# A change to a kernel

A Trainium2 kernel in raw Bass. Each change is traced through the code before it is run; then its result is given, and at the end why.

## The inputs

From the reference program:

~~~python
D_MODEL = 1024
BATCH = 1
SEQ = 512
DEPTH = 2
HEAD_DIM = 64
BLOCK = 128
A_Q_HEADS = 8
A_KV_HEADS = 2
A_WINDOW = 128
B_Q_HEADS = 8
B_KV_HEADS = 2
CMP_LEN = 32
CMP_STRIDE = 16
CMP_HIDDEN = 128
SLC_LEN = 64
N_SLC = 16
N_LOCAL_SLC = 2
B_WINDOW = 512
D_FF = 2816
CONV_WIDTH = 3
ROPE_THETA = 10000.0
EPS = 1e-6
TINY = 1e-30
A_WIDTH = A_Q_HEADS * HEAD_DIM
A_KV_WIDTH = A_KV_HEADS * HEAD_DIM
B_WIDTH = B_Q_HEADS * HEAD_DIM
B_KV_WIDTH = B_KV_HEADS * HEAD_DIM
N_NSA_GATES = 3 * B_Q_HEADS
IN_SIZES = (A_WIDTH, A_KV_WIDTH, A_KV_WIDTH,
            B_WIDTH, B_KV_WIDTH, B_KV_WIDTH, B_KV_WIDTH, B_KV_WIDTH, B_KV_WIDTH, B_KV_WIDTH,
            N_NSA_GATES, D_MODEL, D_MODEL)
IN_COLS = sum(IN_SIZES)
N_A_LAYERS = DEPTH // 2
N_B_LAYERS = DEPTH - N_A_LAYERS
DN_HEADS = 8
DN_HEAD_DIM = D_MODEL // DN_HEADS
DN_WIDTH = DN_HEADS * DN_HEAD_DIM
CONV_K = 4
DN_CHUNK = 64
DA_HEADS = 8
DA_HEAD_DIM = D_MODEL // (2 * DA_HEADS)
DA_V_DIM = 2 * DA_HEAD_DIM
Q_BLOCK = 128
def setup_inputs(seed=0):
    out = dict(first_inputs(seed))
    for name, value in second_inputs(seed + 1).items():
        if name != "x":
            out[name + "_2"] = value
    return out
def setup_inputs(seed=0):
    import zlib
    import numpy as np
    out = dict(_drawn_inputs(seed))
    spreads = {}
    factors = {'cmp_b1': 3.075,
     'ffn_conv_b': 3.242,
     'a_norm_w_2': 6.255,
     'b_lambda_2': 7.12,
     'b_subln_w_2': 6.424}
    for name, (base, spread) in spreads.items():
        noise = np.random.default_rng([zlib.crc32(name.encode()), seed]).standard_normal(out[name].shape)
        drawn = base * np.exp(spread * noise) if base else spread * noise
        out[name] = __import__('jax').numpy.asarray(drawn.astype(out[name].dtype))
    for name, factor in factors.items():
        out[name] = (out[name] * factor).astype(out[name].dtype)
    return out
~~~

## The kernel

This version passes the check below. Parts that the changes do not touch are left out, as marked.

~~~python
from contextlib import ExitStack, contextmanager
import math
import numpy as np
import concourse.bass as bass
from concourse import mybir
F32 = mybir.dt.float32
I32 = mybir.dt.int32
U32 = mybir.dt.uint32
F32R = mybir.dt.float32r
ALU = mybir.AluOpType
ACT = mybir.ActivationFunctionType
AX = mybir.AxisListType.X
P = 128
T = 512
NT = T // P
D = 1024
KD = D // P
LAYERS = 2
HD = 64
# ... lines 20 to 23 left out
NC = 31
# ... lines 25 to 28 left out
ALPHA = (2 * LAYERS) ** 0.25
SCALE = HD ** -0.5
KC, VC, QA, KA, QB, KS, KW, NFM = 0, 1, 2, 6, 7, 11, 12, 13
# ... lines 32 to 69 left out
class Sequence:
    def __init__(self, eng, settled, old, new, *channels):
        self.eng, self.settled, self.old, self.new = eng, settled, old, new
# ... lines 73 to 79 left out
    def step(self, mark=None, ch=None, inc=1):
        ch = ch or self.chief
        self.n[ch] = self.n.get(ch, 0) + inc
        if mark:
            self.new.marks[self.tag + mark] = {ch: (self.n[ch], [name for name, _ in self.loops])}
        return inc
# ... lines 86 to 88 left out
    def value(self, ch, n, loops, back=None):
# ... lines 90 to 105 left out
    def at(self, mark, of=None, back=None, first=False):
        counts = self.old.marks.get(self.tag + mark) or self.old.marks.get(mark)
        if counts is None:
            return 1
        ch = of or next(iter(counts))
        n, loops = counts[ch]
        return self.value(ch, n, [] if first else loops, back)
    def so_far(self, ch=None):
        ch = ch or self.chief
        return self.value(ch, self.n[ch], [name for name, _ in self.loops])
    def following(self, ch, plus=1):
# ... lines 117 to 134 left out
        self.new.count[name] = count
        for ch, n in self.n.items():
# ... lines 137 to 139 left out
    def count_of(self, tile, low, high):
        self.eng.sem_inc(self.settled, 1)
        return self.eng.value_load(tile, min_val=low, max_val=high)
def build(nc, ins, out, old, new):
    ctx = ExitStack()
    with ctx:
        def sb(name, shape, dt=F32):
            return ctx.enter_context(nc.sbuf_tensor(name, shape, dt))
        def semaphore(name):
            return ctx.enter_context(nc.semaphore(name))
        pe_done, act_done, dve_done, pool_done = (semaphore(n) for n in ("pe_done", "act_done", "dve_done", "pool_done"))
        slot_used = semaphore("slot_used")
        weights_cast, weights_split = semaphore("weights_cast"), semaphore("weights_split")
        settled = semaphore("settled")
        const_in, positions_in, gains_in, small_in, result_out = (
            semaphore(n) for n in ("const_in", "positions_in", "gains_in", "small_in", "result_out"))
        x_in = [semaphore(f"x_in{k}") for k in range(KD)]
# ... lines 157 to 162 stand in the diff
         hidden_turned, hidden_high, hidden_low, output_out, gather_number, scatter_number) = (
            [semaphore(f"{n}{m}") for m in range(2)]
# ... lines 165 to 167 left out
        psum = ctx.enter_context(nc.psum_tensor("psum", [P, 8, 512], F32))
        const = sb("const", [P, CC_COLS])
        def cc(name):
            return const[:, CC[name][0]:CC[name][1]]
        ident, ones, perm = cc("ident"), cc("ones"), cc("perm")
# ... lines 173 to 180 left out
        conv = sm("conv").rearrange("p (t c) -> p t c", c=4)
        router = s2("router").rearrange("p (l k c) -> p l k c", l=2, c=36)
# ... lines 183 to 189 stand in the diff
            .rearrange("p (a c) -> p a c", a=R)
        x = sb("x", [P, KD, T])
# ... lines 192 to 194 left out
        def rounded(name, part):
            tiles, cols = part.shape[1:]
            twin = nc.alloc_sbuf_tensor_at(name, [P, tiles * cols], F32R, offset=arena_start + 4 * part.offset)
            return twin.rearrange("p (a c) -> p a c", a=tiles)
        used = [0]
        def take(*dims):
            n = int(np.prod(dims))
            start = used[0]
            used[0] += -(-n // 8) * 8
            assert used[0] <= ARENA, used[0]
            part = arena[:, start:start + n]
            if len(dims) > 1:
                letters = "abcd"[:len(dims)]
                part = part.rearrange(f"p ({' '.join(letters)}) -> p {' '.join(letters)}",
                                      **dict(zip(letters, dims)))
            return part
# ... lines 211 to 216 left out
        sq = sigb
# ... lines 218 to 266 left out
        sq2 = qkvz[:, 0:KD * T].rearrange("p (a t) -> p a t", t=T)
# ... lines 268 to 293 left out
        eg_b, beta_b, rs2, total2 = tg_b[0], tg_b[1], K0_b, M_b[0]
# ... lines 295 to 314 left out
        sq3 = take(KD, T)
# ... lines 316 to 323 left out
        rs3 = take(T)
# ... lines 325 to 327 left out
        sq3_r, xlow3_r = (rounded(n, v) for n, v in (
            ("sq3_r", sq3), ("xlow3_r", xlow3)))
        kda_r, oda_r = ([rounded(f"{name}_r{k}", part[:, k:k + 1])[:, 0] for k in range(KD)]
                        for name, part in (("kda", kda), ("oda", oda)))
        wo2_high = two_highs("wo2_high", sq3[:, 0:4])
# ... lines 333 to 344 stand in the diff
        idx = take(JOBS)
        jobs = take(JOBS)
# ... lines 347 to 353 stand in the diff
        rnd = take(4)
        xg = take(D)
# ... lines 356 to 359 left out
        ym = take(D)
        ew_r, ehigh_r = ([rounded(f"{name}_r{p}", part[:, p:p + 1])[:, 0] for p in range(SLOTS_JOB)]
                         for name, part in (("ew", ew), ("ehigh", ehigh)))
        first_rows = [rounded(n, v) for n, v in (
            ("first_rows_high", place_hot), ("first_rows_low", ym.rearrange("p (k c) -> p k c", c=P)))]
# ... lines 365 to 368 left out
        hd = {m: nc.dram_tensor(f"rows_in_{m}", (T, D), F32, kind="Internal").ap() for m in ("m0", "m1")}
# ... lines 370 to 381 left out
        FIRST_HEADS = 3
# ... lines 383 to 394 left out
        def width(p):
# ... lines 396 to 398 left out
        def _(sp):
# ... lines 400 to 424 left out
            def fill_experts(m):
# ... lines 426 to 436 left out
                first = expert(0)
# ... lines 438 to 441 left out
                with sp.Fori(0, last) as i:
                    here, ahead = expert(i), expert(i + 1)
                    for t in range(SLOTS_JOB):
                        sp.wait_ge(expert_used[m], i * SLOTS_JOB + (9 + t))
                        load((8 + t) % SLOTS_JOB, up_rows(ahead, t) if t < KD else down_rows(here, t - KD))
                final = expert(last)
                for f in range(4):
                    sp.wait_ge(expert_used[m], last * SLOTS_JOB + (9 + f))
# ... lines 450 to 452 left out
            sp.wait_ge(dve_done, seq.at("L0.down.g"))
            sp.dma_start(small[:, apart:SM_COLS], ins["small"][1][:, apart:SM_COLS]) \
                .then_inc(small_in, seq.step("L1.small", ch="dma_small", inc=16))
            fill(change, FIRST_SLOTS // R + 1)
            sp.wait_ge(dve_done, seq.at("L1.n4.t7"))
            sp.dma_start(small[:, 0:S2_COLS], ins["small2"]) \
                .then_inc(small_in, seq.step("small2", ch="dma_small", inc=16))
            at_stream = FIRST_SLOTS // R + 1
            for m, before in ((0, 40 // R - 1), (1, 32 // R)):
                fill(at_stream, at_stream + before)
# ... lines 463 to 469 stand in the diff
        def _(pool):
            seq = Sequence(pool, settled, old, new, "pool", "dma_g0", "dma_g1", "dma_y0", "dma_y1")
            pool.sem_inc(pool_done, seq.step(inc=16))
            for i in range(2):
                pool.dma_start(scratch[:, i, :], ins["ids"]).then_inc(rows_gathered[i], seq.step(ch=f"dma_g{i}", inc=16))
                pool.dma_start(scratch[:, 2 + i, :], ins["ids"]) \
                    .then_inc(rows_scattered[i], seq.step(ch=f"dma_y{i}", inc=16))
# ... lines 477 to 540 left out
            def at(table):
                return bass.IndirectOffsetOnAxis(ap=table, axis=0)
# ... lines 543 to 596 left out
        def _(pe):
# ... lines 598 to 668 left out
                            mm.then_inc(slot_used, seq.step(f"{stage}.t{i}", ch="slot"))
# ... lines 670 to 676 stand in the diff
                        for t in range(NT):
# ... lines 678 to 683 stand in the diff
                    mm.then_inc(slot_used, seq.step(f"{stage}.s{s}", ch="slot"))
                    if between:
                        between(s)
            def sums_in_parts(stage, acc, src, apart, bank=7):
                for n, k in enumerate(apart[:-1]):
                    pe.wait_ge(act_done, seq.at(f"{stage}.sq{k}"))
                    pe.matmul(psum[:, bank, :], ones, src[:, k, :], start=(n == 0), stop=False)
                pe.wait_ge(dve_done, seq.at(f"{stage}.acc"))
                pe.matmul(psum[:, bank, :], ones, acc, start=(len(apart) == 1), stop=False)
                pe.wait_ge(act_done, seq.at(f"{stage}.sq{apart[-1]}"))
                pe.matmul(psum[:, bank, :], ones, src[:, apart[-1], :], start=False, stop=True) \
                    .then_inc(pe_done, seq.step(f"{stage}.ss"))
            def added_sums(stage, acc, bank=7, done="ss", pre="acc"):
# ... lines 697 to 707 stand in the diff
            for l in range(LAYERS):
              with seq.layer(l):
# ... lines 710 to 725 left out
                for kv in range(2):
                    pe.wait_ge(dve_done, seq.at(f"fm.d{10 + kv}"))
                    pe.wait_ge(dve_done, seq.at(f"cmp.b{kv}"))
                    for s in range(2):
                        w = slot().rearrange("p (l c) -> p l c", c=P)
                        for i in range(8):
                            two = 8 * s + i
# ... lines 733 to 775 left out
                def turn(p):
# ... lines 777 to 779 left out
                    for g in range(2):
                        src = pbuf[:, 2 * (p % 2) + g, :]
# ... lines 782 to 788 left out
                def weigh(p):
                    j, kind, qt, kts = CHAIN[p]
                    cols_out = slice(0, P) if kind == "A" else slice(P, 2 * P)
                    first, last = kind in ("A", "cmp"), kind in ("A", "win")
# ... lines 793 to 857 left out
                if l == LAYERS - 1:
                    for _ in range(PAD):
                        pe.matmul(psum[:, 7, 0:2], ident, slot()[:, 0:2], start=True, stop=True) \
                            .then_inc(slot_used, seq.step(ch="slot"))
                idle_products(3, 7)
            def layer_norm_sums(stage, sq, acc=None, banks=(7, 6)):
                if acc is not None:
                    pe.wait_ge(dve_done, seq.at(f"{stage}.acc"))
                    pe.matmul(psum[:, banks[0], :], ones, acc, start=True, stop=False)
                    pe.wait_ge(dve_done, seq.at(f"{stage}.r{KD - 1}"))
# ... lines 868 to 876 stand in the diff
                      30: (dve_done, "d7.X6"), 31: (dve_done, "d7.lt")}
# ... lines 878 to 888 left out
            def norm_sum(m):
                pe.wait_ge(act_done, seq.at(f"nq{m}.sq"))
# ... lines 891 to 1061 left out
            layer_norm_sums("l0", sq2, total2, (7, 1))
            def experts(m, xsrc):
                stage, rs_ = {"m0": ("l0", rs2), "m1": ("l1", rs3)}[m]
                w = router[:, int(m[1])]
# ... lines 1066 to 1075 stand in the diff
                        for t in range(NT):
# ... lines 1077 to 1082 stand in the diff
                    if i == 0:
                        for k in range(4):
# ... lines 1085 to 1089 left out
                    for k in range(4):
                        mm = pe.transpose(psum[:, 4 + i % 4, k * P:(k + 1) * P],
                                          x[:, 4 * half + k, t * P:(t + 1) * P], ident)
# ... lines 1093 to 1171 left out
                pe.wait_ge(hidden_low[mi], n)
                pe.wait_ge(output_out[mi], n)
# ... lines 1174 to 1204 stand in the diff
                hd_, qt = u // 4, u % 4
                if qt == 0:
# ... lines 1207 to 1214 left out
            for r in range(2 * FIRST_HEADS):
# ... lines 1216 to 1219 left out
                if r == 0:
                    pe.wait_ge(act_done, seq.at("vda0.out"))
# ... lines 1222 to 1272 left out
            done = 0
# ... lines 1274 to 1317 left out
            pe.sem_inc(settled, 1)
# ... lines 1319 to 1328 left out
            layer_norm_sums("l1", sq3, total3)
# ... lines 1330 to 1336 stand in the diff
                act.sem_inc(output_out[mi], 1)
# ... lines 1338 to 1343 left out
            def cast_weights(passed_over=0):
                r, value = seq.arrival("stream_act")
                act.wait_ge(slot_in[r], value)
                act.wait_ge(slot_used, seq.following("stream_act", -1 - passed_over))
                act.activation(highs[:, r % HIGHS, :], ring[:, r, :], ACT.Copy) \
                    .then_inc(weights_cast, seq.step(ch="cast"))
                seq.step(ch="stream_act")
            def high(stage, k, dst, src):
                act.wait_ge(dve_done, seq.at(f"{stage}.h{k}"))
                act.activation(dst[:, k, :], src[:, k, :], ACT.Copy) \
                    .then_inc(act_done, seq.step(f"{stage}.hi{k}"))
# ... lines 1355 to 1358 left out
            def logs_and_exponentials():
                act.preload_act_table_set("natural_log_exp_and_others")
# ... lines 1361 to 1382 left out
            for l in range(LAYERS):
              with seq.layer(l):
# ... lines 1385 to 1418 left out
                for kv in range(2):
                    act.wait_ge(slot_used, seq.at(f"cmp.u{kv}"))
                    act.activation(hid[:, kv, :], psum[:, 1 + kv, 0:2 * NC], ACT.Gelu_apprx_tanh,
                                        bias=sm("b1")[:, kv:kv + 1]).then_inc(act_done, seq.step(f"cmp.hid{kv}"))
# ... lines 1423 to 1431 left out
                def exps(p):
# ... lines 1433 to 1436 left out
                    for g in range(2):
# ... lines 1438 to 1441 left out
                        act.activation(pbuf[:, u, 0:width(p)], psum[:, u, 0:width(p)], ACT.Exp, bias=c[:, 1, :],
                                       scale=SCALE, accum_out=c[:, 2, :]).then_inc(act_done, seq.step(f"h{p}.e"))
                def evict(p):
                    two = slice(2 * (p % 2), 2 * (p % 2) + 2)
# ... lines 1446 to 1448 left out
                    if CHAIN[p][1] == "cmp":
                        dst, src = ptbuf[0:NC, two, 0:P], psum[0:NC, 4:6, 0:P]
                    else:
                        dst, src = ptbuf[:, two, 0:width(p)], psum[:, 4:6, 0:width(p)]
# ... lines 1453 to 1462 left out
                for t in (3, 0, 1, 2):
                    act.activation(values[:, :, t, :], psum[:, 4 + t, 0:3 * P].rearrange("p (b c) -> p b c", b=3), ACT.Copy,
                                   scale=token_rs[:, t:t + 1]).then_inc(act_done, seq.step())
# ... lines 1466 to 1553 left out
                for c in (7, 0, 1, 2, 3, 4, 5, 6):
# ... lines 1555 to 1558 left out
                    act.activation(sq[:, c, :], psum[:, c, :], ACT.Square) \
                        .then_inc(act_done, seq.step(f"n4.sq{c}"))
                if l + 1 == LAYERS:
# ... lines 1562 to 1570 stand in the diff
                    act.activation(sq_[:, k, :], x[:, k, :], ACT.Square) \
                        .then_inc(act_done, seq.step(f"{stage}.sq{k}"))
                act.wait_ge(pe_done, seq.at(f"{stage}.ss"))
                act.activation(rs_, psum[:, banks[1], :], ACT.Ln, bias=cc("lneps"), scale=1.0 / D) \
                    .then_inc(act_done, seq.step())
                act.wait_ge(act_done, seq.so_far())
                act.activation(rs_, rs_, ACT.Exp, scale=-0.5).then_inc(act_done, seq.step(f"{stage}.rs"))
                for k in range(KD):
                    if k == 4 and stage in ROUTED:
                        act.wait_ge(pe_done, seq.at(f"{ROUTED[stage]}.rc"))
                        act.activation(s2("ab")[:, 0:NT + 36], psum[:, 5, 0:NT + 36], ACT.Copy)                             .then_inc(act_done, seq.step(f"{stage}.rc"))
# ... lines 1582 to 1591 stand in the diff
            def decay_terms():
                act.wait_ge(small_in, seq.at("small2"))
# ... lines 1594 to 1598 left out
                act.activation(sc[:, 3, 0:8], s2("alog"), ACT.Exp).then_inc(act_done, seq.step())
                act.wait_ge(dve_done, seq.at("ab.abs"))
                act.activation(sc[:, 2, :], sc[:, 1, :], ACT.Exp, scale=-1.0).then_inc(act_done, seq.step())
                act.wait_ge(act_done, seq.so_far())
                act.activation(sc[:, 2, :], sc[:, 2, :], ACT.Ln, bias=cc("one")).then_inc(act_done, seq.step("ab.sp"))
            act.wait_ge(dve_done, seq.at("dn.zeros"))
            def dn_out(n):
                act.wait_ge(slot_used, seq.at(f"dn.t{n}"))
                if n >= 24:
                    act.activation(z_of(n - 24), psum[:, DN_BANK[n], :], ACT.Copy).then_inc(act_done, seq.step(f"dn.d{n}"))
# ... lines 1609 to 1639 left out
            for n in range(24):
# ... lines 1641 to 1647 left out
                if n >= 6 and n % 6 < 2:
                    first = 4 * (n // 6 - 1) + 2 * (n % 6)
# ... lines 1650 to 1756 left out
            def experts(m, which):
# ... lines 1758 to 1778 left out
                def cast(p, landed):
# ... lines 1780 to 1804 left out
                for c in range(KD + AHEAD):
                    if c == 4:
                        first_rows_out()
                    cast(c, 16)
                rows_out(1)
                silu(SLOTS_JOB + KD, 4)
                with act.Fori(0, last) as i:
                    for t in range(SLOTS_JOB):
                        if t == 3:
                            hidden_out(i)
                        if t == 8:
                            silu(i * SLOTS_JOB + 28)
# ... lines 1817 to 1822 stand in the diff
                act.wait_ge(rows_scattered[mi], n * 16 + 16)
                rows = yd[m].rearrange("(c t p) d -> t p c d", p=P, c=2)
                for t in range(NT):
                    act.dma_start(y2[:, t], rows[t]).then_inc(rows_back[t], seq.step(f"{m}.y2{t}", ch=f"dma_b{t}", inc=16))
# ... lines 1827 to 1840 stand in the diff
                for _ in range(4):
                    cast_weights()
                act.wait_ge(slot_used, seq.at(f"vda{half}.s3"))
                for t in range(NT):
                    act.activation(vda[:, t, 512 * half:512 * half + 512], psum[:, 4 * half + t, :], ACT.Copy) \
# ... lines 1846 to 1848 left out
            def qk_out(r):
                bank = bank_of[r] if r < 2 * FIRST_HEADS else (5, 7)[r % 2]
                dst, hd_ = QK_TILES[r]
                act.wait_ge(slot_used, seq.at(f"qk.t{r}"))
                act.activation(dst[:, hd_, :], psum[:, bank, :], ACT.Copy).then_inc(act_done, seq.step(f"qk.d{r}"))
# ... lines 1854 to 1859 left out
            def exps2(u):
# ... lines 1861 to 1865 left out
                for s_ in range(2):
                    act.activation(pda[:, 2 * (u % 3) + s_, 0:w], psum[:, 2 * (u % 2) + s_, 0:w], ACT.Exp,
                                   bias=c[:, 2 + s_:3 + s_], scale=SCALE, accum_out=c[:, 4 + s_:5 + s_]) \
# ... lines 1869 to 1920 left out
        def _(dve):
# ... lines 1922 to 1924 left out
            def split_weights(n, of=None):
                for i in range(n):
                    c = seq.n["stream_dve"]
                    high = highs[:, c % HIGHS, :] if of is None else of[i]
                    dve.wait_ge(weights_cast, seq.following("split"))
                    dve.tensor_tensor(ring_r[:, c % R, :], ring[:, c % R, :], high.bitcast(F32), ALU.subtract).then_inc(weights_split, seq.step(ch="split"))
                    seq.step(ch="stream_dve")
# ... lines 1932 to 1937 left out
            def low(stage, k, dst, src, hi):
                dve.wait_ge(act_done, seq.at(f"{stage}.hi{k}"))
                dve.tensor_tensor(dst[:, k, :], src[:, k, :], hi[:, k, :].bitcast(F32), ALU.subtract) \
                    .then_inc(dve_done, seq.step(f"{stage}.lo{k}"))
# ... lines 1942 to 1974 left out
            def make_angles():
# ... lines 1976 to 1991 left out
                src = ang
                for c in (c1, c2, c3):
                    dve.scalar_tensor_tensor(red, turns, -c, src, ALU.mult, ALU.add).then_inc(dve_done, seq.step())
                    dve.wait_ge(dve_done, seq.so_far())
                    src = red
# ... lines 1997 to 2010 left out
            for l in range(LAYERS):
              with seq.layer(l):
# ... lines 2013 to 2219 left out
                else:
                    def next_low(k):
                        with seq.layer():
                            dve.wait_ge(act_done, seq.at(f"xdn.hi{k}"))
                            dve.tensor_tensor(xl[k], x[:, k, :], xh[:, k, :].bitcast(F32), ALU.subtract) \
                                .then_inc(dve_done, seq.step(f"xdn.lo{k}"))
                residual_and_lows("n4", h, lambda k: psum[:, k, :] if 4 <= k < 7 else h[:, k, :], gains[:, l, 3, :], next_low)
# ... lines 2227 to 2237 stand in the diff
                dve.wait_ge(dve_done, seq.so_far())
                for k in range(KD):
                    if stage in ROUTED:
# ... lines 2241 to 2251 stand in the diff
                return v.unsqueeze(1).to_broadcast([P, n, v.shape[1]])
            def across(v, w):
# ... lines 2254 to 2256 left out
            def step(*args, mark=None, op=None):
                op(*args).then_inc(dve_done, seq.step(mark))
                dve.wait_ge(dve_done, seq.so_far())
            dve.memset(U3, 0.0).then_inc(dve_done, seq.step("dn.zeros"))
            split_weights(2)
# ... lines 2262 to 2355 left out
            def level_step(g, lev):
                X, M, width = Xc_b[g % 2], M_b[g % 2], slice(0, 4 * HD)
# ... lines 2358 to 2443 left out
            def add_mix(stage, r, ps):
                dve.scalar_tensor_tensor(x[:, r, :], x[:, r, :], ALPHA, ps, ALU.mult, ALU.add) \
                    .then_inc(dve_done, seq.step(f"{stage}.r{r}"))
# ... lines 2447 to 2453 left out
            for r in range(8):
                dve.wait_ge(slot_used, seq.at(f"wo.t{r}"))
                add_mix("l0", r, psum[:, WO_BANK[r % 4], :])
# ... lines 2457 to 2459 left out
                if r < 8 - HIGHS:
                    split_weights(1)
                if 0 < r < KD - 1:
                    dve.wait_ge(dve_done, seq.at(f"l0.r{r}"))
# ... lines 2464 to 2475 stand in the diff
                TT, TS, STT = dve.tensor_tensor, dve.tensor_scalar, dve.scalar_tensor_tensor
                gl, el = lg[:, :, 0:NG], lg[:, :, NG:NG + NE]
                def col(i):
                    return rc[:, i, :]
                def reduce(dst, src, op):
                    dve.tensor_reduce(dst, src, AX, op).then_inc(dve_done, seq.step())
                    dve.wait_ge(dve_done, seq.so_far())
                g0, g1, g2, g3 = (rt[i][:, :, 0:NG] for i in range(4))
                reduce(col(0), gl, ALU.max)
                step(g0, gl, across(col(0), NG), ALU.subtract, op=TT, mark=f"{m}.ge")
# ... lines 2486 to 2492 left out
                dve.reciprocal(col(2), col(1)).then_inc(dve_done, seq.step())
# ... lines 2494 to 2550 left out
                for c in range(2):
                    half = slice(NT * c, NT * c + NT)
                    step(place_hot[:, half], rows(cc("places")), across(pos[:, half], P), ALU.is_equal, op=TT,
                         mark=f"{m}.hot{c}")
# ... lines 2555 to 2579 left out
                def first_rows_rest():
                    for b in range(2):
                        high, low = (v[:, 4 * b:4 * b + 4].rearrange("p k c -> p (k c)") for v in first_rows)
                        dve.wait_ge(rows_high[mi], b + 1)
                        TT(low, psum[:, b, :], high.bitcast(F32), ALU.subtract).then_inc(rows_low[mi], 1)
                def gated(job, bank=3):
                    dve.wait_ge(gate_silu[mi], job + 1)
                    TT(hs, sg, psum[:, bank, :], ALU.mult).then_inc(hidden_made[mi], 1)
# ... lines 2588 to 2597 left out
                with dve.Fori(0, last) as i:
                    for t in range(SLOTS_JOB):
# ... lines 2600 to 2603 left out
                            rows_rest(i + 2)
# ... lines 2605 to 2632 stand in the diff
            step(lam[:, 0:128].rearrange("p (a d) -> p a d", a=2), lp[:, :, 0, :], lp[:, :, 1, :], ALU.mult,
                 op=dve.tensor_tensor)
            dve.tensor_reduce(lam[:, 130:132], lam[:, 0:128].rearrange("p (a d) -> p a d", a=2), AX, ALU.add) \
                .then_inc(dve_done, seq.step("lam.s"))
            split_weights(7 + 2 * FIRST_HEADS)
# ... lines 2638 to 2641 left out
            def maxima2(u):
# ... lines 2643 to 2645 left out
                banks = psum[:, 2 * (u % 2):2 * (u % 2) + 2, :]
# ... lines 2647 to 2691 left out
            for r in range(8):
                dve.wait_ge(slot_used, seq.at(f"wo2.t{r}"))
                add_mix("l1", r, psum[:, WO2_BANK[r], :])
                seq.note(f"wo2.d{r}")
                if r < 4:
                    split_weights(1)
                if 0 < r < KD - 1:
                    dve.wait_ge(dve_done, seq.at(f"l1.r{r}"))
# ... lines 2700 to 2706 stand in the diff
    def put(name, a):
        c[:, CC[name][0]:CC[name][1]] = a
    i = np.arange(P)
    put("ident", np.eye(P))
    put("ones", np.ones((P, P)))
# ... lines 2712 to 2750 left out
def by_token(w, width=512):
# ... lines 2752 to 2832 left out
def kernel(**inputs):
# ... lines 2834 to 2837 left out
    for _ in range(3):
# ... lines 2839 to 2842 left out
        new = Book()
# ... lines 2844 to 2848 left out
~~~

## The check

Each version is built for the chip and then run in the instruction-level simulator with its race detector on. The run must end, and the outputs must be finite and agree with the reference within bounds. A version can fail by a data race, a semaphore race, a deadlock, NaN or inf, wrong values, a read of memory that it has not written, or a refusal by the build. The simulator fills memory that was never written with NaN and refuses most reads of bytes that still belong to an earlier tile. The race detector takes semaphore waits and drains, with what follows from them, as order. Queue order serves between TensorE's matmuls and transposes, except in the row-tile case below; on another engine it does not order a compute instruction's write after an earlier compute instruction's read, whatever the distance. It also counts as data races, when nothing orders them, two engines on one PSUM bank and 32-partition quadrant, reads included; two matmuls from different row tiles of one tiling mode into one bank and quadrant; and two Pool instructions in which different Q7 cores both read or both write the same 16 partitions, the cores being counted from each operand's start partition. A wait on an engine's compute instruction covers its earlier compute instructions. Most reads of SBUF or PSUM bytes last written under another tensor's name are refused, padding included.

## Change 1, to the kernel above

~~~diff
--- before.py
+++ after.py
@@ -157,6 +157,7 @@
         rows_gathered, rows_scattered, rows_written = (
             [semaphore(f"{n}{i}") for i in range(2)] for n in ("rows_gathered", "rows_scattered", "rows_written"))
         rows_back = [semaphore(f"rows_back{t}") for t in range(NT)]
+        residual_back = [semaphore(f"residual_back{m}") for m in range(2)]
         slot_in = [semaphore(f"slot_in{r}") for r in range(R)]
         expert_in = [[semaphore(f"expert_in{m}_{p}") for p in range(SLOTS_JOB)] for m in range(2)]
         (expert_used, expert_cast, expert_split, rows_turned, rows_high, rows_low, gate_silu, hidden_made,
@@ -183,7 +184,7 @@
         norm_rows = s2("ln").rearrange("p (a k) -> p a k", k=KD)
         bias_rows = s2("conv")[:, 0:72].rearrange("p (l c) -> p l c", c=36)
         rs_column, bias_logits = s2("ab")[:, 0:NT], s2("ab")[:, NT:NT + 36]
-        LOGIT_BANK = (0, 2, 3, 4)
+        LOGITS_TURNED, LOGITS = 0, 2
         ROUTED = {"l0": "m0", "l1": "m1"}
         ring = sb("ring", [P, R, D])
         ring_r = nc.alloc_sbuf_tensor_at("ring_rounded", [P, R * D], F32R, offset=nc.sbuf_base - 4 * R * D) \
@@ -333,12 +334,12 @@
         used[0] = 0
         ew = take(SLOTS_JOB, D)
         ehigh = take(SLOTS_JOB, D)
-        sq4 = ehigh[:, 0:4].rearrange("p a (b t) -> p (a b) t", t=T)
+        residual = ehigh[:, 0:4]
         htm = ehigh[:, 4:8]
         yt = ehigh[:, 8:12]
         y2 = ew[:, 0:8].rearrange("p (a b) c -> p a b c", b=2)
-        rs4 = ew[:, 8, 0:T]
         lg = take(NT, 36)
+        lg_turned = take(T)
         rt_all = take(6 * NT, 32)
         rt = [rt_all[:, NT * i:NT * i + NT] for i in range(6)]
         rc = take(24, NT)
@@ -347,7 +348,6 @@
         jwork = take(1, NE + 8)
         place_hot, job_hot, chosen_of = take(2 * NT, P), take(2 * NT, JOBS), take(2 * NT, NE)
         spot = take(4, 2 * NT)
-        sums_diag = place_hot[:, 0:NT]
         token_of = chosen_of.rearrange("p n e -> p (n e)")[:, 0:JOBS]
         gidx = take(1)
         sidx = take(1)
@@ -463,7 +463,7 @@
                 at_stream += before
                 fill_experts(m)
             for k in range(KD):
-                sp.wait_ge(act_done, seq.at(f"m1.x{k}"))
+                sp.wait_ge(act_done if k % 2 else dve_done, seq.at(f"m1.x{k}"))
                 sp.dma_start(out[:, k, :], x[:, k, :]).then_inc(result_out, seq.step(ch="dma_out", inc=16))
             sp.wait_ge(result_out, seq.so_far("dma_out"))
         @blk.gpsimd
@@ -670,7 +670,7 @@
             def idle_products(n, bank):
                 for _ in range(n):
                     pe.matmul(psum[:, bank, :], ones, const[:, 0:512], start=True, stop=True)
-            def token_major(stage, src, width, banks=(0, 1, 2, 3), between=None, first=None):
+            def token_major(stage, src, width, banks=(0, 1, 2, 3), between=None, first=None, evicted=None):
                 for s in range(4):
                     w = [v.rearrange("p (k c) -> p k c", c=512) for v in weights()]
                     for kk in range(2):
@@ -678,6 +678,8 @@
                             k = 2 * s + kk
                             if first and t == 0:
                                 pe.wait_ge(dve_done, seq.at(f"{first}.lo{k}"))
+                            if evicted and k == 0:
+                                pe.wait_ge(act_done if t % 2 else dve_done, seq.at(f"{evicted}.x{t}"))
                             mm = product(psum[:, banks[t], 0:width],
                                          [v[:, k, t * P:(t + 1) * P] for v in src],
                                          [v[:, kk, 0:width] for v in w], k == 0, k == KD - 1)
@@ -697,11 +699,6 @@
                 pe.wait_ge(dve_done, seq.at(f"{stage}.{pre}"))
                 pe.matmul(psum[:, bank, :], ones, acc, start=True, stop=True) \
                     .then_inc(pe_done, seq.step(f"{stage}.{done}"))
-            def column_sums(stage, src, bank=7, pre="sq", done="ss", written=act_done, order=range(KD)):
-                for i, k in enumerate(order):
-                    pe.wait_ge(written, seq.at(f"{stage}.{pre}{k}"))
-                    mm = pe.matmul(psum[:, bank, :], ones, src[:, k, :], start=(i == 0), stop=(i == KD - 1))
-                mm.then_inc(pe_done, seq.step(f"{stage}.{done}"))
             both = (oab8_r, h_r)
             def both_parts(k):
                 return [v[:, k, :] for v in both]
@@ -868,9 +865,13 @@
                     pe.matmul(psum[:, banks[0], :], ones, x[:, KD - 1, :], start=False, stop=True) \
                         .then_inc(pe_done, seq.step(f"{stage}.sum"))
                     idle_products(2, 5)
-                column_sums(stage, sq, banks[1])
-                if stage == "m0":
-                    idle_products(5, 5)
+                for k in (0, 1, 2, 3, 4, 6):
+                    if k < 4:
+                        pe.wait_ge(act_done, seq.at(f"{stage}.sq{k}"))
+                    else:
+                        pe.wait_ge(dve_done, seq.at(f"{stage}.two{k}"))
+                    mm = pe.matmul(psum[:, banks[1], :], ones, sq[:, k, :], start=(k == 0), stop=(k == 6))
+                mm.then_inc(pe_done, seq.step(f"{stage}.ss"))
             z_weights = []
             z_free = {24: (act_done, "dn.d20"), 25: (act_done, "dn.d21"), 26: (act_done, "dn.d24"),
                       27: (act_done, "nq14.ln"), 28: (dve_done, "d7.M0"), 29: (act_done, "d7.Ts6"),
@@ -1066,10 +1067,8 @@
                 pe.wait_ge(dve_done, seq.at(f"fold{m}"))
                 for k in range(KD):
                     pe.wait_ge(dve_done, seq.at(f"{stage}.c{k}"))
-                    for t in range(NT):
-                        mm = pe.matmul(psum[:, LOGIT_BANK[t], 0:36], x[:, k, t * P:(t + 1) * P], w[:, k, :],
-                                       start=(k == 0), stop=(k == KD - 1))
-                    mm.then_inc(pe_done, seq.step(f"{m}.lk{k}"))
+                    pe.matmul(psum[0:36, LOGITS_TURNED, :], w[:, k, :], x[:, k, :], start=(k == 0), stop=(k == KD - 1)) \
+                        .then_inc(pe_done, seq.step(f"{m}.lk{k}"))
                     if k == 3:
                         pe.matmul(psum[:, 5, NT:NT + 36], ones, bias_rows[:, int(m[1]), :], start=True, stop=True)
                         pe.wait_ge(act_done, seq.at(f"{stage}.rs"))
@@ -1077,6 +1076,11 @@
                             mm = pe.matmul(psum[:, 5, t:t + 1], rs_[0:1, t * P:(t + 1) * P], ones[0:1, 0:1],
                                            start=True, stop=True)
                         mm.then_inc(pe_done, seq.step(f"{m}.rc"))
+                pe.wait_ge(act_done, seq.at(f"{m}.lgT"))
+                for t in range(NT):
+                    mm = pe.transpose(psum[:, LOGITS, t * 36:(t + 1) * 36], lg_turned[0:36, t * P:(t + 1) * P],
+                                      ident[0:36, 0:36])
+                mm.then_inc(pe_done, seq.step(f"{m}.lg"))
                 meet(f"{m}.route")
                 for i in range(8):
                     t, half = i // 2, i % 2
@@ -1174,31 +1178,22 @@
                 for f in range(4):
                     down(8 + f, f, last * SLOTS_JOB + (9 + f))
                 meet(f"{m}.back")
-                for k in range(KD):
-                    pe.matmul(psum[:, 7, :], ones, x[:, k, :], start=(k == 0), stop=False)
-                idle_products(5, 6)
-                def row_sums(t):
-                    pe.wait_ge(dve_done, seq.at(f"{m}.dg{t}"))
-                    return pe.matmul(psum[:, 7, t * P:(t + 1) * P], ones, sums_diag[:, t, :], start=False, stop=(t == NT - 1))
+                idle_products(14, 7)
                 for t in range(NT):
-                    pe.wait_ge(dve_done, seq.at(f"{m}.yt{t}"))
+                    pe.wait_ge(act_done if t < NT - 1 else dve_done, seq.at(f"{m}.norm{t}"))
                     for k in range(KD - 1):
                         mm = pe.transpose(psum[:, k, t * P:(t + 1) * P], yt[:, t, k * P:(k + 1) * P], ident)
                         if t == NT - 1:
                             mm.then_inc(pe_done, seq.step(f"{m}.f{k}"))
-                    if t:
-                        row_sums(t - 1)
-                row_sums(NT - 1).then_inc(pe_done, seq.step(f"{m}.sum"))
-                pe.wait_ge(dve_done, seq.at(f"{m}.r0"))
+                    if t < NT - 1:
+                        idle_products(1, 7)
                 for t in range(NT):
-                    mm = pe.transpose(psum[:, 0, t * P:(t + 1) * P], yt[:, t, (KD - 1) * P:KD * P], ident)
+                    mm = pe.transpose(psum[:, KD - 1, t * P:(t + 1) * P], yt[:, t, (KD - 1) * P:KD * P], ident)
                 mm.then_inc(pe_done, seq.step(f"{m}.f{KD - 1}"))
-                pe.wait_ge(dve_done, seq.at(f"{m}.r1"))
-                layer_norm_sums(m, sq4, banks=(7, 1))
             experts("m0", x)
             pe.sem_inc(settled, 1)
             x_parts = (sq3_r, xlow3_r)
-            token_major("vda0", x_parts, 512, first="xda")
+            token_major("vda0", x_parts, 512, first="xda", evicted="m0")
             token_major("vda1", x_parts, 512, (4, 5, 6, 7))
             bank_of = [0, 1, 2, 3, 5, 7]
             def scores2(u):
@@ -1330,7 +1325,7 @@
             experts("m1", x)
         @blk.scalar
         def _(act):
-            seq = Sequence(act, settled, old, new, "act", "dma_h0", "dma_h1", "dma_b0", "dma_b1", "dma_b2", "dma_b3", "cast", "stream_act")
+            seq = Sequence(act, settled, old, new, "act", "dma_h0", "dma_h1", "dma_b0", "dma_b1", "dma_b2", "dma_b3", "dma_r0", "dma_r1", "cast", "stream_act")
             seq.step(ch="stream_act", inc=R)
             act.sem_inc(act_done, seq.step(inc=64))
             for mi in range(2):
@@ -1562,9 +1557,6 @@
                     cast_weights(4 + passed)
                 rstd("n4")
                 cast_weights(4 + passed)
-            def da_high(k):
-                act.wait_ge(act_done, seq.at(f"m0.x{k}"))
-                act.activation(sq3_r[:, k, :], x[:, k, :], ACT.Copy).then_inc(act_done, seq.step(f"xda.hi{k}"))
             def layer_norm(stage, which, sq_, rs_, banks=(7, 6)):
                 for k in range(KD):
                     act.wait_ge(dve_done, seq.at(f"{stage}.c{k}"))
@@ -1582,10 +1574,10 @@
                     act.wait_ge(dve_done, seq.at(f"{stage}.n{k}"))
                     act.activation(x[:, k, :], x[:, k, :], ACT.Identity, bias=norm_rows[:, 2 * which + 1, k:k + 1],
                                    scale=norm_rows[:, 2 * which, k:k + 1]).then_inc(act_done, seq.step(f"{stage}.x{k}"))
-                    if stage == "m0" and k:
-                        da_high(k - 1)
-                if stage == "m0":
-                    da_high(KD - 1)
+                    if stage in ROUTED and k == 4:
+                        act.wait_ge(pe_done, seq.at(f"{ROUTED[stage]}.lk{KD - 1}"))
+                        act.activation(lg_turned[0:36], psum[0:36, LOGITS_TURNED, :], ACT.Copy) \
+                            .then_inc(act_done, seq.step(f"{ROUTED[stage]}.lgT"))
             for k in range(KD):
                 act.wait_ge(dve_done, seq.at(f"L{LAYERS - 1}.n4.x{k}"))
                 act.activation(xh[:, k, :], x[:, k, :], ACT.Copy).then_inc(act_done, seq.step(f"xdn.hi{k}"))
@@ -1817,6 +1809,8 @@
                             rows_out(i + 2)
                         cast((KD + AHEAD + t) % SLOTS_JOB, i * 16 + 32)
                     result_out(i, i * SLOTS_JOB + 32)
+                act.dma_start(residual, hd[m].rearrange("(t p) d -> p t d", p=P)) \
+                    .then_inc(residual_back[mi], seq.step(f"{m}.residual", ch=f"dma_r{mi}", inc=16))
                 hidden_out(last)
                 result_out(last, n * SLOTS_JOB + SLOTS_JOB)
                 meet(f"{m}.back")
@@ -1827,14 +1821,33 @@
                 if m == "m0":
                     cast_weights()
                     cast_weights()
+                logs_and_exponentials()
+                gain, shift = norm_rows[:, 2 * which, :], norm_rows[:, 2 * which + 1, :]
+                def in_order(*args, mark=None, **kw):
+                    act.activation(*args, **kw).then_inc(act_done, seq.step(mark))
+                    act.wait_ge(act_done, seq.so_far())
                 for t in range(NT):
-                    act.wait_ge(dve_done, seq.at(f"{m}.yt{t}"))
-                    act.activation(sq4[:, 0:2, :].rearrange("p a t -> p (a t)"), yt[:, t, :], ACT.Copy,
-                                   accum_out=rc[:, 0, t:t + 1]).then_inc(act_done, seq.step(f"{m}.sy{t}"))
-                    act.wait_ge(act_done, seq.so_far())
-                    if t == 0:
-                        logs_and_exponentials()
-                layer_norm(m, which, sq4, rs4, (7, 1))
+                    minus_mean, squares, scale, offset = (rc[:, i, t:t + 1] for i in (1, 2, 3, 4))
+                    act.wait_ge(dve_done, seq.at(f"{m}.mean{t}"))
+                    in_order(y2[:, t, 0, :], yt[:, t, :], ACT.Square, bias=minus_mean, accum_out=squares)
+                    in_order(scale, squares, ACT.Ln, bias=cc("lneps"), scale=1.0 / D)
+                    in_order(scale, scale, ACT.Exp, scale=-0.5)
+                    in_order(offset, minus_mean, ACT.Copy, scale=scale, mark=f"{m}.stats{t}")
+                    if t < NT - 1:
+                        act.activation(yt[:, t, :], yt[:, t, :], ACT.Identity, bias=offset, scale=scale) \
+                            .then_inc(act_done, seq.step(f"{m}.norm{t}"))
+                def to_features(k):
+                    act.wait_ge(pe_done, seq.at(f"{m}.f{k}"))
+                    act.activation(x[:, k, :], psum[:, k, :], ACT.Identity, bias=shift[:, k:k + 1], scale=gain[:, k:k + 1]) \
+                        .then_inc(act_done, seq.step(f"{m}.x{k}"))
+                def high_features(k):
+                    act.wait_ge(act_done if k % 2 else dve_done, seq.at(f"m0.x{k}"))
+                    act.activation(sq3_r[:, k, :], x[:, k, :], ACT.Copy).then_inc(act_done, seq.step(f"xda.hi{k}"))
+                for k in range(1, KD, 2):
+                    to_features(k)
+                    if m == "m0":
+                        for n in {1: (0,), 3: (1, 2), 5: (3, 4), 7: (5, 6, 7)}[k]:
+                            high_features(n)
             experts("m0", 1)
             act.sem_inc(settled, 1)
             for half in range(2):
@@ -2227,11 +2240,16 @@
             def centre(stage, k, rs_):
                 dve.wait_ge(pe_done, seq.at(f"{stage}.sum"))
                 dve.wait_ge(dve_done, seq.at(f"{stage}.r{k}"))
-                dve.scalar_tensor_tensor(x[:, k, :], psum[:, 7, :], -(ALPHA if stage in ("m0", "m1") else 1.0) / D,
-                                         x[:, k, :], ALU.mult, ALU.add).then_inc(dve_done, seq.step(f"{stage}.c{k}"))
-            def layer_norm(stage, rs_):
+                dve.scalar_tensor_tensor(x[:, k, :], psum[:, 7, :], -1.0 / D, x[:, k, :], ALU.mult, ALU.add).then_inc(dve_done, seq.step(f"{stage}.c{k}"))
+            def add_squares(stage, sq_):
+                for k in (4, 6):
+                    dve.wait_ge(act_done, seq.at(f"{stage}.sq{k + 1}"))
+                    dve.tensor_tensor(sq_[:, k, :], sq_[:, k, :], sq_[:, k + 1, :], ALU.add) \
+                        .then_inc(dve_done, seq.step(f"{stage}.two{k}"))
+            def layer_norm(stage, sq_, rs_):
                 for k in range(KD):
                     centre(stage, k, rs_)
+                add_squares(stage, sq_)
                 scale_rows(stage, rs_)
             def scale_rows(stage, rs_):
                 dve.wait_ge(act_done, seq.at(f"{stage}.rs"))
@@ -2241,11 +2259,6 @@
                         dve.wait_ge(pe_done, seq.at(f"{ROUTED[stage]}.lk{k}"))
                     dve.tensor_tensor(x[:, k, :], x[:, k, :], rs_, ALU.mult) \
                         .then_inc(dve_done, seq.step(f"{stage}.n{k}"))
-                    if stage == "m0" and k >= 3:
-                        low("xda", k - 3, xlow3_r, x, sq3_r)
-                if stage == "m0":
-                    for k in range(KD - 3, KD):
-                        low("xda", k, xlow3_r, x, sq3_r)
             def th(v):
                 return v.rearrange("p (t h) -> p t h", h=8)
             def rows(v, n=NT):
@@ -2464,12 +2477,12 @@
                 if r < KD - 1:
                     add_up(total2, lambda k: x[:, k, :], r)
                     seq.note("l0.acc")
-            layer_norm("l0", rs2)
+            layer_norm("l0", sq2, rs2)
             def experts(m):
-                dve.wait_ge(pe_done, seq.at(f"{m}.lk{KD - 1}"))
+                dve.wait_ge(pe_done, seq.at(f"{m}.lg"))
                 dve.wait_ge(act_done, seq.at({"m0": "l0.rc", "m1": "l1.rc"}[m]))
                 for t in range(NT):
-                    dve.scalar_tensor_tensor(lg[:, t, :], psum[:, LOGIT_BANK[t], 0:36], rs_column[:, t:t + 1],
+                    dve.scalar_tensor_tensor(lg[:, t, :], psum[:, LOGITS, t * 36:(t + 1) * 36], rs_column[:, t:t + 1],
                                              bias_logits, ALU.mult, ALU.add).then_inc(dve_done, seq.step())
                 meet(f"{m}.route")
                 seq.note(f"{m}.start")
@@ -2605,28 +2618,31 @@
                         split((KD + AHEAD + t) % SLOTS_JOB, i * SLOTS_JOB + (KD + AHEAD + 1 + t))
                 hidden_rest(last)
                 meet(f"{m}.back")
-                def row_sums(t):
-                    dve.wait_ge(act_done, seq.at(f"{m}.sy{t}"))
-                    dve.tensor_scalar(sums_diag[:, t, :], ident, rc[:, 0, t:t + 1], 1.0 / ALPHA, ALU.mult, ALU.mult) \
-                        .then_inc(dve_done, seq.step(f"{m}.dg{t}"))
+                dve.wait_ge(residual_back[mi], seq.at(f"{m}.residual"))
+                for t in range(NT):
+                    step(residual[:, t, :], residual[:, t, :], ALPHA, None, ALU.mult, op=TS)
+                if m == "m0":
+                    split_weights(2)
                 for t in range(NT):
                     dve.wait_ge(rows_back[t], seq.at(f"{m}.y2{t}"))
-                    step(yt[:, t, :], y2[:, t, 0, :], col(12)[:, t:t + 1], None, ALU.mult, op=TS)
+                    step(yt[:, t, :], y2[:, t, 0, :], col(12)[:, t:t + 1], residual[:, t, :], ALU.mult, ALU.add, op=STT)
                     dve.scalar_tensor_tensor(yt[:, t, :], y2[:, t, 1, :], col(13)[:, t:t + 1], yt[:, t, :],
-                                                  ALU.mult, ALU.add).then_inc(dve_done, seq.step(f"{m}.yt{t}"))
-                    if t:
-                        row_sums(t - 1)
-                for k in range(KD + 2):
-                    if k < KD:
-                        dve.wait_ge(pe_done, seq.at(f"{m}.f{k}"))
-                        add_mix(m, k, psum[:, k % (KD - 1), :])
-                    if k == 0:
-                        row_sums(NT - 1)
-                    if k >= 2:
-                        centre(m, k - 2, rs4)
-                if m == "m0":
-                    split_weights(2)
-                scale_rows(m, rs4)
+                                             ALU.mult, ALU.add, accum_out=col(0)[:, t:t + 1]).then_inc(dve_done, seq.step())
+                    dve.wait_ge(dve_done, seq.so_far())
+                    step(col(1)[:, t:t + 1], col(0)[:, t:t + 1], -1.0 / D, None, ALU.mult, op=TS, mark=f"{m}.mean{t}")
+                dve.wait_ge(act_done, seq.at(f"{m}.stats{NT - 1}"))
+                step(yt[:, NT - 1, :], yt[:, NT - 1, :], col(3)[:, NT - 1:NT], col(4)[:, NT - 1:NT], ALU.mult, ALU.add,
+                     op=TS, mark=f"{m}.norm{NT - 1}")
+                gain, shift = (norm_rows[:, {"m0": 2, "m1": 6}[m] + i, :] for i in range(2))
+                def to_features(k):
+                    dve.wait_ge(pe_done, seq.at(f"{m}.f{k}"))
+                    TS(x[:, k, :], psum[:, k, :], gain[:, k:k + 1], shift[:, k:k + 1], ALU.mult, ALU.add) \
+                        .then_inc(dve_done, seq.step(f"{m}.x{k}"))
+                for k in range(0, KD, 2):
+                    to_features(k)
+                    if m == "m0":
+                        for n in {0: (), 2: (0, 1), 4: (2, 3), 6: (4, 5, 6, 7)}[k]:
+                            low("xda", n, xlow3_r, x, sq3_r)
             experts("m0")
             LAM_INIT = 0.8 - 0.6 * math.exp(-0.3 * 1)
             lp = s2("lam").rearrange("p (a b d) -> p a b d", a=2, b=2)
@@ -2700,7 +2716,7 @@
                 if r < KD - 1:
                     add_up(total3, lambda k: x[:, k, :], r)
                     seq.note("l1.acc")
-            layer_norm("l1", rs3)
+            layer_norm("l1", sq3, rs3)
             experts("m1")
 def constants():
     c = np.zeros((P, CC_COLS), np.float32)
~~~

### Trace

1. The diff in order.
 - Two semaphores `residual_back[m]` are added.
 - `LOGIT_BANK` becomes bank 0 (turned logits) and bank 2 (logits).
 - `sq4`, `rs4` and `sums_diag` go. `residual = ehigh[:, 0:4]` and `lg_turned = take(T)` (512 floats, 2 KiB) come.
 - SP's result waits split by parity.
 - `token_major` gains `evicted`; `column_sums` goes.
 - `layer_norm_sums` sums six products, with `two4` and `two6` made by DVE.
 - Router products become `[36, 512]`, then a copy and four transposes.
 - The tail after the experts normalises by token in `yt`, transposes into banks 0..7, then applies gain and shift.
 - ACT gains channels `dma_r0/1`, the residual DMA, statistics, odd features and the `xda` highs.
 - DVE gains the squares' sums, ALPHA times the residual, means, even features and the `xda` lows.

2. Does the residual DMA overwrite `ehigh` slots 0..3 while they are in use? SP loads slot `(8 + t) % SLOTS_JOB`: with 12 slots, up rows t=4..7 of the next job go to slots 0..3, and the final `down(8 + f, ...)` uses slots 8..11. So slots 0..3 last hold up rows 4..7 of job `last`. In ACT's last trip, i = last-1, `silu(i * SLOTS_JOB + 28)` precedes the new DMA; its argument fits a count starting at 12 plus every use through that job's eighth up slot. `result_out(i, i * SLOTS_JOB + 32)` then covers the four down uses. The bodies of `silu` and `result_out` are left out, but these arguments are use counts. PE's use follows DVE's split, so both readers are done. The casts of the final down rows touch 8..11 only. The slots are free.

3. Is `hd[m]` complete when ACT's queue reads it? Pool's gathers need every written row, and PE's products, which `silu` awaits, need the gathered rows. The wait on `rows_written` is in lines left out, but the chain runs through it. Rows `(t p)` agree with `yt`'s token order. `dma_r{mi}` counts 16, and DVE waits on `residual_back[mi]`, a separate semaphore for each m, so no other increment can meet it.

4. The squares' sums. ACT writes sq0..sq7 after each c{k}. DVE runs c0..c7 first, then waits for sq5 and adds 4 and 5, then waits for sq7 and adds 6 and 7. PE takes 0,1,2,3 on ACT's marks and 4,6 on `two`; start at k=0, stop at k=6, eight squares in all. ACT's `rs` awaits `ss`, and DVE's scaling follows `add_squares`. No cycle.

5. Router shapes. `w[:, k, :]` is [128,36] and `x[:, k, :]` is [128,512], so the output is [36,512], one bank. ACT copies `psum[0:36, 0, :]` after lk7. Each transpose takes [36,128] with `ident[0:36, 0:36]` into [128,36] at columns 0, 36, 72, 108 of bank 2. No accumulation crosses those columns, and all start at partition 0. DVE waits for `lg` before reading bank 2. Banks 0 and 2 were both used for logits before, after the same c{k} waits.

6. Can the logit copy deadlock? ACT at k=4 first awaits `rc`, then n4, writes x4, then awaits lk7. PE reaches lk7 after c4..c7, all issued by DVE before scaling; `rc` needs only `rs`. DVE's n5..n7 need lk5..lk7, not ACT's x. The cycle is absent.

7. Does `lg_turned` share bytes with a live tensor of the previous layout? It starts 144 floats after `ehigh`'s end, at float 24720 if slots are 12, and is written while DVE may still read `rs2` or `rs3` for n5..n7. The offsets of `K0_b` and `rs3` are left out. This cannot be closed from the printed lines. `ARENA` is also unseen; growth is 512 floats.

8. Tail arithmetic on DVE. `residual` is multiplied by ALPHA after its wait, each `step` waiting. Then yt = y2[0]*col12 + residual, and the second STT adds y2[1]*col13 with `accum_out` to col 0 under an add; a wait precedes the mean, col1 = -sum/D. Operands all lie in SBUF from partition 0. Columns 0..4 do not touch 12 and 13.

9. ACT's statistics. After `mean{t}`, Square with bias -mean writes scrap into `y2[:, t, 0, :]`, whose DVE read is covered by that wait. Ln, Exp and Copy each wait for their predecessor; the Trainium skill's Vector page reports stale reads of a ScalarE accumulator output used as the next op's `scale` with no semaphore between. Copy with a pointer scale appears at `scale=token_rs[:, t:t + 1]` too. Identity gives yt*scale + offset, the normalised row. For t=3 DVE waits for `stats3` and does it with two fp32 pointer scalars. PE's choice of semaphore per t agrees.

10. Transposes. PE writes bank k columns t*128 for k=0..6; f{k} is set at t=3. Bank 7 takes idle products, then its four transposes in queue order, then f7. ACT reads banks 1,3,5,7 and DVE 0,2,4,6, each after f{k}, so no bank has two engines. Gain rows: m0 has which=1, so row 2 on both engines; DVE's m1 uses 6, matching which=3 if the call, left out, passes that.

11. The `xda` exchange by hand. DVE x0, x2, then lo0, lo1; ACT x1, hi0, x3, hi1, hi2. hi2 needs x2, issued before lo0. Then DVE x4, lo2, lo3 against ACT x5, hi3, hi4; last DVE x6, lo4..7 against ACT x7, hi5..7. Every wait points to work already issued ahead. lo{k} after hi{k} covers x{k} from either engine.

12. PE's next banks: `vda0` writes banks 0..3 and waits for x0..x3 on the right semaphore. `vda1` writes 4..7 with no `evicted`. Is that a race? `vda0` awaits `xda.lo7`; lo7 follows DVE's x6 and ACT's hi7, itself after x7 and x5. All eight reads precede `vda1`.

13. Could `sq3_r` or `xlow3_r` overlap `yt`? hi0 may now run while PE still reads `yt` for f2..f7. `yt` spans floats 20480..24575; the offsets of `sq3` and `xlow3` are left out. y2 and `residual` are finished by the last mean. Open, not shown to fail.

14. `split_weights(2)` moves earlier on DVE; its two casts are issued by ACT before the statistics, and depend on slots, not on DVE's tail. No cycle. SP's output waits match the producers' parity.

15. No printed line gives a fault. The remaining risks are hidden arena overlaps (`lg_turned` with `rs2`/`rs3`, `sq3_r` with `yt`), either a data race, and the arena limit. The riskiest visible access is the residual DMA into `ehigh[:, 0:4]`, closed by `silu(i * SLOTS_JOB + 28)`. The forecast is a pass, with a data race as the chief alternative.

Verdict before the run: it passes the check (chance of passing: 71 in 100).

### Result

The version passed the check. It also gave the right result on a Trainium2 chip.

## Why change 1 passed

A near version failed with a data race:

~~~text
PsumBankConflict: PSUM bank conflict (core 0): Activation READ(psum) and the earlier DVE READ(psum) both use PSUM bank 0, partitions 0-31, and nothing orders them: the earlier instruction is DVE instruction #2992 and engine Activation is only synchronized with DVE instructions through #2991.
[cut]
~~~

From that version to this one:

~~~diff
--- before.py
+++ after.py
@@ -680,6 +680,5 @@
                                 pe.wait_ge(dve_done, seq.at(f"{first}.lo{k}"))
                             if evicted and k == 0:
-                                pe.wait_ge(dve_done, seq.at(f"{evicted}.x{t}"))
-                                pe.wait_ge(act_done, seq.at(f"{first}.hi{t}"))
+                                pe.wait_ge(act_done if t % 2 else dve_done, seq.at(f"{evicted}.x{t}"))
                             mm = product(psum[:, banks[t], 0:width],
                                          [v[:, k, t * P:(t + 1) * P] for v in src],
@@ -1838,10 +1837,16 @@
                         act.activation(yt[:, t, :], yt[:, t, :], ACT.Identity, bias=offset, scale=scale) \
                             .then_inc(act_done, seq.step(f"{m}.norm{t}"))
-                for k in range(KD):
-                    if m == "m0" or k % 2:
-                        act.wait_ge(pe_done, seq.at(f"{m}.f{k}"))
-                        act.activation(sq3_r[:, k, :] if m == "m0" else x[:, k, :], psum[:, k, :], ACT.Identity,
-                                       bias=shift[:, k:k + 1], scale=gain[:, k:k + 1]) \
-                            .then_inc(act_done, seq.step(f"xda.hi{k}" if m == "m0" else f"m1.x{k}"))
+                def to_features(k):
+                    act.wait_ge(pe_done, seq.at(f"{m}.f{k}"))
+                    act.activation(x[:, k, :], psum[:, k, :], ACT.Identity, bias=shift[:, k:k + 1], scale=gain[:, k:k + 1]) \
+                        .then_inc(act_done, seq.step(f"{m}.x{k}"))
+                def high_features(k):
+                    act.wait_ge(act_done if k % 2 else dve_done, seq.at(f"m0.x{k}"))
+                    act.activation(sq3_r[:, k, :], x[:, k, :], ACT.Copy).then_inc(act_done, seq.step(f"xda.hi{k}"))
+                for k in range(1, KD, 2):
+                    to_features(k)
+                    if m == "m0":
+                        for n in {1: (0,), 3: (1, 2), 5: (3, 4), 7: (5, 6, 7)}[k]:
+                            high_features(n)
             experts("m0", 1)
             act.sem_inc(settled, 1)
@@ -2634,14 +2639,9 @@
                     TS(x[:, k, :], psum[:, k, :], gain[:, k:k + 1], shift[:, k:k + 1], ALU.mult, ALU.add) \
                         .then_inc(dve_done, seq.step(f"{m}.x{k}"))
-                if m == "m1":
-                    for k in range(0, KD, 2):
-                        to_features(k)
-                    return
-                to_features(0)
-                for k in range(KD):
-                    dve.wait_ge(dve_done, seq.at(f"m0.x{k}"))
-                    low("xda", k, xlow3_r, x, sq3_r)
-                    for n in ((1, 2, 3) if k == 0 else () if k < 3 else (k + 1,) if k + 1 < KD else ()):
-                        to_features(n)
+                for k in range(0, KD, 2):
+                    to_features(k)
+                    if m == "m0":
+                        for n in {0: (), 2: (0, 1), 4: (2, 3), 6: (4, 5, 6, 7)}[k]:
+                            low("xda", n, xlow3_r, x, sq3_r)
             experts("m0")
             LAM_INIT = 0.8 - 0.6 * math.exp(-0.3 * 1)
~~~

After the expert block, the turned rows lie in PSUM banks 0 to 7, and two engines evict them. The rule that decides the case is on the PSUM skill page and in the message: ScalarE and VectorE may not access one bank and 32-partition quadrant at once, reads included.

In this version each bank has one evicting engine. ACT runs `for k in range(1, KD, 2)`, so it reads banks 1, 3, 5, 7. DVE runs `for k in range(0, KD, 2)`, so it reads 0, 2, 4, 6. Each waits for `{m}.f{k}`. The high parts for `sq3_r` come from `x` in SBUF, after `m0.x{k}`, and touch no PSUM.

In the near version, ACT's loop under `m == "m0"` read `psum[:, k, :]` for every k straight into `sq3_r`, while DVE's `to_features` read every bank too. Each of these reads waited for PE's `f{k}`, and neither engine waited for the other's read of the same bank. The message, Activation READ against DVE READ on bank 0, is likely the pair at k = 0: DVE's `to_features(0)` and ACT's first activation.

The next writer is guarded by the same parity: `vda0` waits on `act_done if t % 2 else dve_done`. The PSUM page reports such a read pair raising the collision on trn2; no chip run of the near version is shown.

The trace in hindsight. Step 10 decided it: "ACT reads banks 1,3,5,7 and DVE 0,2,4,6", which is exactly what the near version lacked. Step 12 closes the following writes of banks 0 to 7. One sentence is false: step 13 says that y2 is finished by the last mean, but ACT's Square writes scrap into `y2[:, t, 0, :]` after `mean{t}`, as step 9 itself says. It does no harm, because DVE's `norm3` waits for `stats3`, and PE's last transposes, and so every `f{k}`, wait for `norm3`. Recounted: 24720 and 20480 agree, and `silu` in the last trip gives last*12+16, as step 2 needs.

Step 15 ranked the residual DMA as the riskiest visible access; the near run shows a break at the PSUM eviction instead. Steps 7 and 13 rested on left-out arena offsets, and steps 2 and 3 partly on left-out bodies. The pass settles, for the checker, the doubts over `lg_turned`, over `sq3_r` against `yt`, and over the arena limit.

To carry over. When the eviction of PSUM banks is shared between ScalarE and VectorE, list the banks each engine reads and check that no bank and quadrant is on both lists without a wait, even if both only read. Check too that the bank's next writer waits on the engine that evicted it, directly or through another engine's later work that had waited for it.
